# A change to a kernel

A Trainium2 kernel in raw Bass. Each change is traced through the code before it is run; then its result is given, and at the end why.

## The inputs

From the reference program:

~~~python
D_MODEL = 1024
BATCH = 1
SEQ = 256
DEPTH = 2
DEC_BATCH = 8
DEC_SEQ = 4
PAST_LEN = 2048
PAGE_SIZE = 128
RET_HEADS = 4
RET_DK = 64
RET_DV = 128
ML_HEADS = 4
ML_DH = 128
CONV_W = 4
RW_HEADS = 8
RW_DH = 64
RW_LORA_W = 64
RW_LORA_A = 64
RW_LORA_G = 128
RET_W = RET_HEADS * RET_DV
ML_W = ML_HEADS * ML_DH
RW_W = RW_HEADS * RW_DH
BRANCH_W = RET_W
N_BRANCH = 3
RW_COLS = 3 * RW_W + RW_LORA_W + RW_LORA_A + RW_LORA_G
IN_SPLITS = (RET_HEADS * RET_DK, RET_HEADS * RET_DK, RET_W, RET_W,
             ML_W, ML_W, ML_HEADS, ML_HEADS, ML_W,
             RW_COLS, N_BRANCH * D_MODEL)
RW_SPLITS = (RW_W, RW_W, RW_W, RW_LORA_W, RW_LORA_A, RW_LORA_G)
N_IN = sum(IN_SPLITS)
D_FF = 2816
N_EXPERTS = 8
TOP_K = 2
D_FF_EXPERT = 1408
N_DENSE = (DEPTH + 1) // 2
N_MOE = DEPTH // 2
CHUNK = 128
NORM_EPS = 1e-6
GN_EPS = 1e-5
RW_GN_EPS = 64e-5
ROPE_BASE = 10000.0
RW_DECAY_SCALE = 0.606531
kernel_name = 'hybrid_retention_mlstm_rwkv7_moe_step'
~~~

The reference program's inputs, by name, type and shape:

~~~text
x_prompt: float32 [1, 256, 1024]
x_sample: float32 [8, 4, 1024]
state_ret: float32 [2, 8, 4, 64, 128]
state_mlstm_C: float32 [2, 8, 4, 128, 128]
state_mlstm_n: float32 [2, 8, 4, 128]
state_mlstm_m: float32 [2, 8, 4]
state_mlstm_conv: float32 [2, 8, 3, 512]
state_rwkv: float32 [2, 8, 8, 64, 64]
state_rwkv_shift: float32 [2, 8, 1792]
norm_mix: float32 [2, 1024]
w_in: float32 [2, 1024, 7944]
ret_gn: float32 [2, 512]
ml_conv_w: float32 [2, 4, 512]
ml_conv_b: float32 [2, 512]
ml_wq: float32 [2, 4, 128, 128]
ml_wk: float32 [2, 4, 128, 128]
ml_bi: float32 [2, 4]
ml_bf: float32 [2, 4]
ml_gn: float32 [2, 512]
ml_skip: float32 [2, 512]
rw_mu: float32 [2, 1792]
rw_w0: float32 [2, 512]
rw_w2: float32 [2, 64, 512]
rw_a0: float32 [2, 512]
rw_a2: float32 [2, 64, 512]
rw_g2: float32 [2, 128, 512]
rw_kk: float32 [2, 512]
rw_ka: float32 [2, 512]
rw_rk: float32 [2, 512]
rw_gn_w: float32 [2, 512]
rw_gn_b: float32 [2, 512]
w_branch: float32 [2, 3, 512, 1024]
w_out: float32 [2, 1024, 1024]
norm_ffn: float32 [2, 1024]
ffn_w_gate: float32 [1, 1024, 2816]
ffn_w_up: float32 [1, 1024, 2816]
ffn_w_down: float32 [1, 2816, 1024]
moe_router: float32 [1, 1024, 8]
moe_w_gate: float32 [1, 8, 1024, 1408]
moe_w_up: float32 [1, 8, 1024, 1408]
moe_w_down: float32 [1, 8, 1408, 1024]
final_norm: float32 [1024]
~~~

## The kernel

This version passes the check below. Parts that the changes do not touch are left out, as marked.

~~~python
from contextlib import ExitStack
import concourse.bass as bass
import numpy as np
from concourse import mybir
F32 = mybir.dt.float32
ACT = mybir.ActivationFunctionType
ALU = mybir.AluOpType
AX_X = mybir.AxisListType.X
P = 128
DEPTH = 2
D = 1024
KT = D // P
TP, SB, ST = 256, 8, 4
# ... lines 14 to 32 left out
NC = TP // CH + 1
# ... lines 34 to 36 left out
RING = 4
# ... lines 38 to 41 left out
LEVELS = (2, 4, 8, 16, 32)
VEC = {}
_at = 0
for _n, _w in (("norm_mix", 8), ("norm_ffn", 8), ("ret_gn", 4), ("conv_w", 16), ("conv_b", 4), ("ml_gn", 4),
               ("ml_skip", 4), ("mu", 14), ("w0", 4), ("a0", 4), ("kk", 4), ("ka", 4), ("rk", 4), ("gn_w", 4),
               ("gn_b", 4), ("final", 8)):
    VEC[_n] = _at
    _at += _w
NVEC = _at
LW = {}
_at = 0
for _n, _w in (("if", KT * 8), ("wq", 512), ("wk", 512), ("lora", 512), ("g2", 512), ("router", KT * NE)):
    LW[_n] = _at
    _at += _w
# ... lines 56 to 69 stand in the diff
    def put(name, a):
        a = np.asarray(a, np.float32)
        c[:a.shape[0], CON[name]:CON[name] + a.shape[1]] = a
    put("ident", np.eye(P))
    put("ones", np.ones((P, P)))
    half = DK // 2
    other = r // DK * DK + (r % DK + half) % DK
    put("swap", (other[:, None] == r[None, :]))
    put("cent128", np.eye(P) - 1.0 / P)
    same = (r[:, None] // DK == r[None, :] // DK)
    put("cent64", np.eye(P) - same / DK)
    put("ones64", same)
    pos = np.concatenate([np.arange(TP), np.tile(PAST + np.arange(ST), SB)]).astype(np.float32)
    inv = (10000.0 ** (-np.arange(half, dtype=np.float64) / half)).astype(np.float32)
# ... lines 84 to 97 left out
    for name, ok in (("p", np.ones((CH, CH), bool)), ("s", blk)):
# ... lines 99 to 114 left out
    put("bmask", r[:, None] // ST == np.arange(SB)[None, :])
    put("bmask2", (r % CH)[:, None] // ST == np.arange(SB)[None, :])
    put("sel", np.repeat(np.eye(8), P, 1))
    put("eps", np.tile([NORM_EPS, GN_EPS, RW_GN_EPS], (P, 1)))
# ... lines 119 to 130 left out
for _n, _w in (("tri", 128), ("iota", MAXB * MB), ("iotac", MAXB), ("first", PLAN_N), ("more", (MAXB - 1) * NE),
               ("rank", MAXEXTRA * (MAXB - 1) * NE), ("expert", MAXEXTRA * (MAXB - 1) * NE),
               ("block", MAXEXTRA * (MAXB - 1) * NE)):
    PC[_n] = _at
    _at += _w
# ... lines 136 to 163 left out
    def __init__(self, sem, per_layer=1):
        self.sem, self.per = sem, per_layer
# ... lines 166 to 169 left out
        self.sem, self.whole, self.offset = whole.sem, whole, offset
    def __call__(self, layer, k=1):
        return self.whole(layer, self.offset + k)
class Turns:
    def __init__(self):
        self.turn, self.used = 0, [0] * RING
    def take(self):
        s = self.turn % RING
# ... lines 178 to 183 left out
    def loop(self, i, turns, padded=0):
        inner = Turns()
        inner.turn = self.turn
        per = [0] * RING
        for k in range(turns):
            per[(self.turn + k) % RING] += 1
        inner.used = [self.used[s] + i * per[s] for s in range(RING)]
        return inner
    def after(self, passes, turns, padded=0):
        for k in range(turns):
            self.used[(self.turn + k) % RING] += passes
        self.turn += passes * (turns + padded)
GROUPS = ([("mx", j) for j in range(4)] + [("mi", 0), ("mf", 0)] + [("mv", j) for j in range(6)] +
          [("rq", j) for j in range(2)] + [("rk", j) for j in range(2)] + [("rv", j) for j in range(6)] +
          [("mo", j) for j in range(4)] + [("rg", j) for j in range(4)] + [("zrw", j) for j in range(ZT)])
# ... lines 199 to 205 stand in the diff
    first = 0
    for name, n in PLACES:
        if name == place:
            return [u for u in range(NEARLY_DONE) if first < PRODUCTS * u + product <= first + n]
        first += n
    return []
def through(kind):
    return 1 + max(n for n, g in enumerate(GROUPS) if g[0] == kind)
def piece_of(kind, j):
    if kind in ("mi", "mf"):
        return None, 0, False
    if kind in ("mv", "rv"):
        return j // 3, j % 3, j % 3 == 2
# ... lines 219 to 222 left out
def build(nc, a, o):
    with ExitStack() as ctx:
        def sb(name, shape):
            return ctx.enter_context(nc.sbuf_tensor(name, shape, F32))
        def sig(name, per_layer=1):
            return Signal(ctx.enter_context(nc.semaphore(name)), per_layer)
# ... lines 229 to 231 left out
        ring = sb("ring", [P, RING, SLOT])
        lw = sb("lw", [P, NLW])
        vec = sb("vec", [P, DEPTH, NVEC])
        con = sb("con", [P, NCON])
# ... lines 236 to 261 left out
        def C(name, w, rows=P, off=0):
            return con[0:rows, CON[name] + off:CON[name] + off + w]
        def V(l, name, j=0):
            return vec[:, l, VEC[name] + j:VEC[name] + j + 1]
# ... lines 266 to 339 left out
        pick_out = at(13272, T)
        yg = at(13560, D)
        comb, posb = at(14600, NE, T), at(16904, NE, T)
        pcon = at(19208, NPC)
        lg, top, gt, eq, cum, ex, posn = (at(20100 + 24 * k, 3, NE) for k in range(7))
        cnt, cnt2 = at(20270, 3), at(20274, 3)
        crow, prow = at(20300, T), at(20600, T)
        slots_n = (MAXB - 1) * NE
        need, rank = at(20900, slots_n), at(20916, slots_n)
        hits, hits2 = at(20940, MAXEXTRA, slots_n), at(21020, MAXEXTRA, slots_n)
        draft = at(21100, PLAN_N)
        plan = ctx.enter_context(nc.sbuf_tensor("plan", [1, PLAN_N], mybir.dt.int32))
        def PCON(name, w, rows=P, off=0):
# ... lines 353 to 359 stand in the diff
        nm_sq, nm_ms, nm_root, nm_xn = sig("nm_sq", 8), sig("nm_ms"), sig("nm_root"), sig("nm_xn", 8)
        proj, evac = sig("proj", NPROJ), sig("evac", NG)
        pads = sig("pads")
        conv_acc, xc_ok = sig("conv_acc"), sig("xc_ok")
        gate_v, gate_s = sig("gate_rows_vector", 2), sig("gate_rows_scalar", 3)
        u_abs, lf_ok = Part(gate_v, 0), Part(gate_v, 1)
        u_exp, gr_ok, er_ok = Part(gate_s, 0), Part(gate_s, 1), Part(gate_s, 2)
        ml_col, ml_colv = sig("ml_col"), sig("ml_colv")
        mqk_p, mqk_e, kdec_ok = sig("mqk_p", 11), sig("mqk_e", 11), sig("kdec_ok")
        ml_bc, ml_wl, ml_ex, ml_pw = sig("ml_bc", 4), sig("ml_wl", 4), sig("ml_ex", 4), sig("ml_pw", 4)
        ml_s = sig("ml_scores", 4)
        ml_nd, ml_ad, ml_h = sig("ml_nd", 4), sig("ml_ad", 4), sig("ml_h", 4)
        ml_cp, ml_cpe, ml_kb, ml_sc, ml_sca = sig("ml_cp"), sig("ml_cpe"), sig("ml_kb", 8), sig("ml_sc", 8), sig("ml_sca", 8)
# ... lines 373 to 392 left out
        w_cx, w_cxe, w_ct = sig("w_cx"), sig("w_cxe"), sig("w_ct")
# ... lines 394 to 404 left out
        ga_p, ga_a, ga_d = sig("gather_p"), sig("gather_a"), sig("gather_d")
        do_p, yg_a, yg_d = sig("down_p"), sig("yg_a"), sig("yg_d")
        sc_p, sc_e = sig("scatter_p"), sig("scatter_e")
        ETURNS, EPAD = FT + DSL, -(FT + DSL) % RING
        CREDIT_H, CREDIT_Y = 3, 2
        TOK = ((0, P), (P, P), (TP, TS))
        block = ctx.enter_context(nc.Block())
        @block.sync
        def _(sp):
            turns = Turns()
            def load(turns, src, width):
                s, n = turns.take()
                if not isinstance(n, int) or n > 0:
# ... lines 418 to 434 stand in the diff
                        slab = a["mix"][l, bass.ds(j * 4 + (len(EARLY) + k), 1), :, 0:12 * P]
                        load(inner, slab.rearrange("a p n -> p (a n)"), 12 * P)
                turns.after(len(UNITS) // 4, 4)
                for k in range(4):
                    load(turns, a["mix"][l, len(EARLY) + len(UNITS) + k], SLOT)
                if l == 0:
                    with sp.Fori(0, NDENSE) as e:
                        inner = turns.loop(e, FT + KT, 1)
                        for f in range(FT):
                            load(inner, a["gu"][bass.ds(e * FT + f, 1)].rearrange("a p n -> p (a n)"), SLOT)
                        for d in range(KT):
                            load(inner, a["down"][bass.ds(e * KT + d, 1)].rearrange("a p n -> p (a n)"), FT * P)
                    turns.after(NDENSE, FT + KT, 1)
# ... lines 448 to 455 left out
                sp.wait_ge(*rw_y(l))
                sp.dma_start(pcon, a["pcon"]).then_inc(ld_con.sem, 16)
                expert(0, 0)
                sp.wait_ge(*plan_ok(0))
                npass = sp.value_load(plan[0:1, PLAN_N - 1:PLAN_N], min_val=NE, max_val=NE + MAXEXTRA)
                with sp.Fori(1, npass) as i:
                    expert(i, sp.value_load(plan[0:1, bass.ds(i, 1)], min_val=0, max_val=NE - 1))
            sp.wait_ge(*nm_xn(2 * DEPTH, KT))
            sp.dma_start(o["y"], xn[:, :, :]).then_inc(st_y.sem, 16)
            sp.wait_ge(st_y.sem, 16)
        @block.tensor
        def _(pe):
# ... lines 468 to 473 left out
            def norm(n):
                for k in range(KT):
                    pe.wait_ge(*nm_sq(n, k + 1))
                    last = mm(ps[:, 0, 0:T], C("ones", P), norm_sq[:, k, :], start=(k == 0), stop=(k == KT - 1))
                last.then_inc(nm_ms.sem, 1)
            current = [None, None]
            def groups(l, first, end):
                for n in range(first, end):
# ... lines 482 to 485 left out
                    if kind in ("mi", "mf"):
                        if kind == "mi":
                            pe.wait_ge(ld_lw.sem, 16 * (l + 1))
                        off = LW["if"] + (4 if kind == "mf" else 0)
                        for k in range(KT):
                            last = mm(bank[0:NH, 0:T], lw[:, off + 8 * k:off + 8 * k + 4], xn[:, k, :],
# ... lines 492 to 494 left out
                    tokens = kind in ("mv", "rv")
# ... lines 496 to 499 left out
                    for k in range(KT):
                        if tokens:
# ... lines 502 to 506 left out
                                pe.wait_ge(*nm_xn(2 * l, k + 1))
                            w0 = 256 * k + P * part
                            last = mm(bank[:, 0:T], ring[:, s, w0:w0 + P], xn[:, k, :],
                                      start=(k == 0), stop=(k == KT - 1))
                    if is_last:
                        last.then_inc(slot_fr[s].sem, 1)
                    else:
                        last.then_inc(proj.sem, 1)
            def head_norm(q, src, sq, centre, ones):
                for j in range(4):
                    last = mm(ps[:, 4 + j, 0:T], centre, src[:, j, :], start=True, stop=True)
                    last.then_inc(hn_c.sem, 1)
                for j in range(4):
                    pe.wait_ge(hn_s.sem, 4 * q + j + 1)
# ... lines 521 to 526 stand in the diff
                        last = pe.transpose(ps[0:m, 4, 8 * i + 4 * r:8 * i + 4 * r + 4],
                                            (rows[0:NH, 0, c0:c0 + m], rows[0:NH, 3, c0:c0 + m])[r],
                                            C("ident", NH, NH))
                last.then_inc(ml_col.sem, 1)
            def mlstm_qk(l):
                pe.wait_ge(*xc_ok(l))
                for n in range(8):
                    h, which = n // 2, ("wq", "wk")[n % 2]
                    if n >= 2:
                        pe.wait_ge(*mqk_e(l, n - 1))
                    mm(ps[:, 5 + n % 2, 0:T], lw[:, LW[which] + P * h:LW[which] + P * h + P], xc[:, h, :],
                       start=True, stop=True).then_inc(mqk_p.sem, 1)
                for i, (c0, m) in enumerate(TOK):
                    pe.wait_ge(*mqk_e(l, 8 + i - 1))
                    for h in range(NH):
                        last = mm(ps[0:m, 5 + i % 2, P * h:P * h + P], xc[:, h, c0:c0 + m],
                                  lw[:, LW["wk"] + P * h:LW["wk"] + P * h + P], start=True, stop=True)
                    last.then_inc(mqk_p.sem, 1)
            def mlstm_head(l, h):
# ... lines 546 to 553 left out
                pick = con[0:NH, CON["sel"] + P * h:CON["sel"] + P * h + P]
# ... lines 555 to 562 left out
                for bank, part in ((7, "num"), (4, "den")):
                    def left(i):
                        rows_ = TOK[i][1]
                        return mvt[0:rows_, i, P * h:P * h + P] if part == "num" else C("ones", P, rows_)
# ... lines 567 to 576 left out
                    else:
                        mm(ps[:, bank, TP:T], C("ones", P), nq, start=False, stop=True,
                           skip_group_check=True).then_inc(ml_nd.sem, 1)
            def mlstm_state(l):
# ... lines 581 to 586 left out
                for h in range(NH):
                    for i in range(2):
                        last = mm(ps[:, 5, h:h + 1], mkt[:, i, P * h:P * h + P], C("ones", 1),
                                  start=(i == 0), stop=(i == 1))
                last.then_inc(ml_cp.sem, 1)
                for b in range(SB):
# ... lines 593 to 595 left out
                    for h in range(NH):
                        mm(ps[:, 6 + b % 2, P * h:P * h + P], kb[0:TS, b % 2, P * h:P * h + P],
                           mvt[0:TS, 2, P * h:P * h + P], start=True, stop=True)
                        last = mm(ps[:, 5, 8 + NH * b + h:9 + NH * b + h], kb[0:TS, b % 2, P * h:P * h + P],
                                  C("ones", 1, TS), start=True, stop=True)
# ... lines 601 to 603 left out
            def retention_rotate(l):
                pe.wait_ge(*evac(l, through("rk")))
                for j in range(4):
                    mm(ps[:, 4 + j, 0:T], C("swap", P), rqk[:, j, :], start=True, stop=True).then_inc(r_sw.sem, 1)
            def retention_keys(l):
                pe.wait_ge(*r_qr(l))
                for i, (c0, m) in enumerate(TOK):
                    for j in range(2):
                        last = pe.transpose(ps[0:m, 4 + i, P * j:P * j + P], qr[:, 2 + j, c0:c0 + m], C("ident", P))
# ... lines 613 to 664 left out
            def rwkv_prepare(l):
                pe.wait_ge(*w_thl(l))
                pe.wait_ge(*hn_y(l, 2))
                for n in range(12):
# ... lines 669 to 673 left out
                    mm(ps[:, 4 + n % 2, 0:T], lw[r, off:off + P], (lora_g if which == 2 else lora_in)[r, :],
                       start=True, stop=True).then_inc(w_lora.sem, 1)
                    if n >= 2:
                        fill(l, 1)
                pe.wait_ge(*w_lorae(l, 12))
                pe.wait_ge(*w_sq(l))
                for j in range(4):
                    mm(ps[:, 4 + j, 0:T], C("ones64", P), rw_e1[:, j, :], start=True, stop=True)\
                        .then_inc(w_ss.sem, 1)
                fill(l, 24)
                pe.wait_ge(*w_rk(l))
                pe.wait_ge(*w_ssq(l, 4))
                for j in range(4):
                    mm(ps[:, 4 + j, 0:T], C("ones64", P), rw_e2[:, j, :], start=True, stop=True)\
                        .then_inc(w_bo.sem, 1)
                fill(l, 24)
                for c in range(NC):
                    w = CH if c < NC - 1 else TS
                    for j in range(4):
                        last = pe.transpose(ps[0:w, 2 + c % 2, P * j:P * j + P], zs[:, 8 + j, CH * c:CH * c + w],
                                            C("ident", P))
# ... lines 695 to 697 left out
                fill(l, 12)
                pe.wait_ge(*w_vte(l, 5))
            def rwkv_gram(l):
                pe.wait_ge(*w_pre(l))
                for c in range(NC):
                    for p in range(2):
# ... lines 704 to 710 left out
                        if n >= 4:
                            fill(l, 1)
# ... lines 713 to 723 left out
                fill(l, 24)
            def rwkv_invert(l):
# ... lines 726 to 728 left out
                for m in range(len(LEVELS)):
# ... lines 730 to 747 left out
                    if m < len(LEVELS) - 1:
                        for q in range(5):
                            pe.wait_ge(*w_pe(l, 3 * m + q // 2 + 1))
                            for k in range(4):
                                u = 4 * q + k
                                last = pe.transpose(ps[0:CH, 2 + q, P * k:P * k + P], Xc[:, u, :],
                                                    C("ident", P))
                            last.then_inc(w_t.sem, 1)
            def rwkv_tokens(l):
                fill(l, 2)
                pe.wait_ge(*w_pe(l, 15))
                for c in range(NC):
                    for j in range(NP4):
                        last = pe.transpose(ps[:, 2 + c, P * j:P * j + P], BK[:, j, c, :], C("ident", P))
                    last.then_inc(w_bt.sem, 1)
            def head_cols(h):
                return slice(CH * h, CH * h + CH)
            def sample_old_state(l, j0):
                if j0 == 0:
                    pe.wait_ge(ld_rw.sem, 16 * (l + 1))
                for j in (j0, j0 + 1):
                    for b in range(SB):
# ... lines 770 to 777 stand in the diff
                    pe.wait_ge(*w_xt(l, 2))
                    pe.wait_ge(*w_bte(l, 5))
                    pe.wait_ge(*w_sz(l))
                for h in range(2 * NP4):
                    j, p = h // 2, h % 2
                    last = mm(ps[0:CH, 2, head_cols(h)], G[:, c, p, P * j:P * j + CH], UV[:, c, head_cols(h)],
                              start=(h == 0), stop=False, skip_group_check=True)
                if not sample:
                    if c > 0:
                        pe.wait_ge(*w_su(l, c))
                    for j in range(NP4):
                        last = mm(ps[0:CH, 2, P * j:P * j + P], KR[:, j, c, 0:CH], Sbd[:, j, :], start=False,
                                  stop=(j == NP4 - 1), skip_group_check=True)
                last.then_inc(w_r.sem, 1)
# ... lines 792 to 794 left out
                if sample:
                    pe.wait_ge(*w_cxe(l))
                    for j in range(NP4):
                        last = pe.transpose(ps[0:TS, 7, P * j:P * j + P], CX[:, j, 0, :], C("ident", P))
# ... lines 799 to 810 left out
                if c < NC - 2:
                    fill(l, 2)
# ... lines 813 to 822 left out
                    last = mm(ps[CH * p:CH * p + CH, obank, CH * j:CH * j + CH], UV[:, c, head_cols(h)],
                              G[:, c, p, P * j + CH:P * j + P], start=(sample and h < 2), stop=True,
                              skip_group_check=True)
                last.then_inc(w_ob.sem, 1)
                if c < NC - 2:
                    fill(l, 3)
                if c == NC - 2:
                    sample_old_state(l, 2)
            def rwkv_sample_state(l):
                for b in range(SB):
                    pe.wait_ge(*w_kb(l, b + 1))
                    if b >= 2:
                        pe.wait_ge(*w_sta(l, b - 1))
                    for j in range(NP4):
# ... lines 837 to 843 stand in the diff
                              stop=(k == KT - 1))
                if k1 == KT:
                    last.then_inc(u_gate.sem, 1)
            def unit_branch(s, bank, y, k0=0, k1=4):
                for k in range(k0, k1):
                    last = mm(ps[:, bank, 0:T], ring[:, s, P * (KT + k):P * (KT + k) + P], y[:, k, :],
                              start=(k == 0), stop=(k == 3))
                if k1 == 4:
                    last.then_inc(slot_fr[s].sem, 1)
            filled = [0, 0]
            def fill(l, products):
                for _ in range(products):
                    u, k = filled[0] // PRODUCTS, filled[0] % PRODUCTS
                    if k == 0:
                        filled[1] = slab(turns)
                        if u == 0:
                            pe.wait_ge(*evac(l, NG))
                        else:
                            pe.wait_ge(*u_sig(l, u))
                    if k == KT:
                        if u % KT == 0:
                            pe.wait_ge(*hn_y(l, 1 + u // KT))
                        if u > 0:
                            pe.wait_ge(*u_add(l, u))
                    if k < KT:
                        unit_gate(l, filled[1], 0, k, k + 1)
                    else:
                        unit_branch(filled[1], 1, (y_ml, y_ret)[u // KT], k - KT, k - KT + 1)
                    filled[0] = (filled[0] + 1) % (PRODUCTS * NEARLY_DONE)
# ... lines 873 to 896 left out
                        last = mm(ps[:, 6 + d % 2, 0:T], ring[:, s, w0:w0 + P], mixed[:, k, :],
                                  start=(k == 0), stop=(k == KT - 1))
                    last.then_inc((slot_fr[s] if d % 2 else f_out).sem, 1)
            def route():
                for i, (c0, m) in enumerate(TOK):
                    for k in range(KT):
                        pe.wait_ge(*nm_xn(3, k + 1))
                        last = mm(ps[0:m, 6, NE * i:NE * i + NE], xn[:, k, c0:c0 + m],
                                  lw[:, LW["router"] + NE * k:LW["router"] + NE * k + NE],
                                  start=(k == 0), stop=(k == KT - 1))
                last.then_inc(rt_lg.sem, 1)
                for n in range(6):
                    c0, m = TOK[n // 2]
# ... lines 910 to 916 stand in the diff
                        mask = PCON("tri", m, TOK[k][1]) if k == i else C("ones", m, TOK[k][1])
                        mm(ps[0:m, 7, NE * i:NE * i + NE], mask, gt[0:TOK[k][1], k, :], start=(k == 0), stop=(k == i))
                for k, (c0, m) in enumerate(TOK):
                    last = mm(ps[0:1, 7, 32:32 + NE], C("ones", 1, m), gt[0:m, k, :], start=(k == 0), stop=(k == 2))
                last.then_inc(rt_pos.sem, 1)
                pe.wait_ge(*rt_cb(0))
                for bank, src in ((6, ex), (7, posn)):
                    for i, (c0, m) in enumerate(TOK):
                        last = pe.transpose(ps[0:NE, bank, c0:c0 + m], src[0:m, i, :], C("ident", m, m))
                last.then_inc(rt_ct.sem, 1)
            def broadcast_rows():
                pe.wait_ge(*rt_cr(0))
                for n in range(2 * NE):
# ... lines 930 to 932 left out
                    mm(ps[:, 2 * which + e % 2, 0:T], con[0:NE, CON["sel"] + P * e:CON["sel"] + P * e + P],
# ... lines 934 to 992 left out
            def feed_forward():
                with pe.Fori(0, NDENSE) as e:
# ... lines 995 to 1000 left out
                                if f == 0 and w == 0:
                                    pe.wait_ge(*nm_xn(1, k + 1))
                                w0 = P * (KT * w + k)
                                last = mm(ps[:, 2 * (f % 3) + w, 0:T], ring[:, s, w0:w0 + P], xn[:, k, :],
                                          start=(k == 0), stop=(k == KT - 1))
                            last.then_inc((slot_fr[s] if w else g_done).sem, 1)
                    for d in range(KT):
                        s = slab(inner)
                        pe.wait_ge(y_done.sem, e * KT + (d + 1))
                        for f in range(FT):
                            if d == 0:
                                pe.wait_ge(h_done.sem, e * FT + (CREDIT_H + f + 1))
                            last = mm(ps[:, 6 + d % 2, 0:T], ring[:, s, P * f:P * f + P], hid[:, f, :],
# ... lines 1014 to 1020 stand in the diff
                mlstm_columns(l)
                mlstm_qk(l)
                for h in range(NH):
                    mlstm_head(l, h)
                    groups(l, AT_HEADS + 3 * h + 2, AT_HEADS + 3 * h + 3)
                mlstm_state(l)
                pe.wait_ge(*ml_sca(l, 8))
                pe.wait_ge(*ml_cpe(l))
                pe.wait_ge(*ml_out(l))
                head_norm(3 * l, ml_o, ml_sq, C("cent128", P), C("ones", P))
                groups(l, AT_MLNORM, AT_ROTATE)
                pe.wait_ge(*hn_q(l, 4))
                retention_rotate(l)
# ... lines 1034 to 1044 left out
                head_norm(3 * l + 1, ret_o, ret_sq, C("cent128", P), C("ones", P))
                fill(l, 60)
# ... lines 1047 to 1055 left out
                head_norm(3 * l + 2, rw_o, rw_sq, C("cent64", P), C("ones64", P))
# ... lines 1057 to 1065 left out
        def _(act):
# ... lines 1067 to 1073 left out
            def norm(n, npass=None):
                if n % 2 == 1:
                    act.wait_ge(st_rw.sem, 32 * (n // 2 + 1))
                if n == 0:
                    act.wait_ge(ld_x.sem, 16)
# ... lines 1079 to 1087 left out
                A(rstd[:, :], ps[:, 0, 0:T], ACT.Sqrt, scale=1.0 / D, bias=C("eps", 1)).then_inc(nm_root.sem, 1)
            current = [None, 0, 0]
            def projections(l, first, end):
                for n in range(first, end):
# ... lines 1092 to 1094 left out
                        current[0] = (l, kind, piece)
                        current[1:] = turns.take()
                    if is_last:
                        act.wait_ge(slot_fr[current[1]].sem, current[2] + 1)
                    else:
                        act.wait_ge(*proj(l, sum(not piece_of(*g)[2] for g in GROUPS[:n + 1])))
                    src = ps[:, n % 4, 0:T]
                    if kind == "mx":
                        A(mxp[:, j, XPAD:XPAD + TP], src[:, 0:TP], ACT.Copy)
                        dst = mxp[:, j, XPAD + TP:].rearrange("p (b t) -> p b t", b=SB)[:, :, XPAD:]
                        last = A(dst, seq4(src[:, TP:T]), ACT.Copy)
                    elif kind == "zrw":
                        A(z[:, j, 1:1 + TP], src[:, 0:TP], ACT.Copy)
# ... lines 1108 to 1113 stand in the diff
                        m = TOK[part][1]
                        dst = (mvt if kind == "mv" else rvt)[0:m, part, 256 * piece:256 * piece + 256]
                        last = A(dst, ps[0:m, n % 4, 0:256], ACT.Copy)
                    elif kind in ("rq", "rk"):
                        last = A(rqk[:, j + (2 if kind == "rk" else 0), :], src, ACT.Copy,
                                 scale=1.0 if kind == "rq" else DK ** -0.5)
                    elif kind == "mo":
                        last = A(y_ml[:, j, :], src, ACT.Sigmoid)
                    else:
                        last = A(y_ret[:, j, :], src, ACT.Silu)
                    last.then_inc(evac.sem, 1)
            def head_norm(q, src, sq, n, eps):
                for j in range(4):
                    act.wait_ge(hn_x.sem, 4 * q + j + 1)
                    A(sq[:, j, :], src[:, j, :], ACT.Square).then_inc(hn_s.sem, 1)
                for j in range(4):
                    act.wait_ge(hn_v.sem, 4 * q + j + 1)
                    A(sq[:, j, :], ps[:, 4 + j, 0:T], ACT.Sqrt, scale=1.0 / n, bias=C("eps", 1, P, eps))\
# ... lines 1132 to 1209 left out
            def rwkv_invert(l):
# ... lines 1211 to 1222 left out
                unit_gates(l, "tokens")
# ... lines 1224 to 1231 left out
            def rwkv_chunks(l):
                for c in range(NC):
                    if c == NC - 1:
                        act.wait_ge(*w_cx(l))
# ... lines 1236 to 1239 left out
                    if c < NC - 1:
# ... lines 1241 to 1243 left out
                        unit_gates(l, f"chunk{c}")
                unit_gates(l, "samples")
# ... lines 1246 to 1268 left out
            def experts():
# ... lines 1270 to 1272 left out
                    act.wait_ge(xt_p.sem, n + 1)
                    m = TOK[n // 2][1]
                    A(xt[0:m, n // 2, 0:512], ps[0:m, n, :], ACT.Copy).then_inc(xt_a.sem, 1)
                gathered(0)
                for e in range(NE):
                    act.wait_ge(rt_bc.sem, 2 * e + 1)
                    A(comb[:, e, :], ps[:, e % 2, 0:T], ACT.Copy).then_inc(rt_cbe.sem, 1)
                act.wait_ge(*plan_ok(0))
                npass = act.value_load(plan[0:1, PLAN_N - 1:PLAN_N], min_val=NE, max_val=NE + MAXEXTRA)
                with act.Fori(0, npass) as i:
                    for f in range(FT):
                        act.wait_ge(g_done.sem, i * FT + (FT * NDENSE + f + 1))
                        A(esil[:, f % 3, :], ps[:, 2 * (f % 2), 0:MB], ACT.Silu).then_inc(s_done.sem, 1)
                    gathered(i + 1)
# ... lines 1287 to 1293 stand in the diff
                act.wait_ge(*conv_acc(l))
                A(xc, xc, ACT.Silu).then_inc(xc_ok.sem, 1)
                projections(l, AT_CONV, AT_GATES)
                mlstm_gates(l)
                projections(l, AT_KEYS, AT_HEADS)
                mlstm_qk(l)
                for h in range(NH):
                    mlstm_head(l, h)
                    projections(l, AT_HEADS + 3 * h + 2, AT_HEADS + 3 * h + 3)
                mlstm_state(l)
                projections(l, AT_STATE, AT_MLNORM)
                head_norm(3 * l, ml_o, ml_sq, P, 1)
                projections(l, AT_MLNORM, AT_RET)
                retention(l)
# ... lines 1308 to 1323 left out
        def _(dve):
# ... lines 1325 to 1343 left out
            def head_norm(q, src, sq, finish):
# ... lines 1345 to 1350 left out
                if q % 3 == 1:
                    unit_sums(q // 3, "norm", 0, 1)
                link(last)
                finish()
            def histories(l):
                dve.wait_ge(ld_hist.sem, 32 * (l + 1))
# ... lines 1357 to 1377 left out
                            last = STT(accs, ins, w, accs, MUL, ADD)
                        if k < CONV - 1:
                            link(last)
                last.then_inc(conv_acc.sem, 1)
                if l > 0:
                    dve.wait_ge(st_small.sem, 32 * l)
                dve.tensor_copy(conv_out[:, :, 0:XPAD], mxp[:, :, TP:TP + XPAD])
                src = mxp[:, :, XPAD + TP:].rearrange("p j (b t) -> p j b t", b=SB)[:, :, :, ST:]
                link(dve.tensor_copy(conv_out[:, :, XPAD:].rearrange("p j (b t) -> p j b t", b=SB), src))
                conv_out_ok(l)
            def conv_out_ok(l):
                dve.sem_inc(co_ok.sem, 1)
            def mlstm_gates(l):
# ... lines 1391 to 1396 stand in the diff
                dve.wait_ge(*u_exp(l))
                link(TT(R[1], R[1], R[2], SUB))
                link(dve.tensor_tensor_scan(R[3], C("reset_mul", T, NH), R[1], 0.0, MUL, ADD))
                link(TT(R[0], R[0], R[3], SUB))
                link(dve.tensor_tensor_scan(cum, C("reset_add", T, NH), R[0], 0.0, ADD, MAX))
                TSC(cum[:, 0:TP], cum[:, 0:TP], 0.0, None, MAX)
                m0b = end(m0[:, l, :], ST)
                link(TT(seq4(cum[:, TP:T]), seq4(cum[:, TP:T]), m0b, MAX))
                TSC(R[1], cum, -1.0, None, MUL)
                TT(R[2], R[3], cum, ADD)
                link(TT(seq4(arow[0:NH, :]), m0b, seq4(cum[:, TP:T]), SUB))
                if l > 0:
                    dve.wait_ge(st_ml.sem, 64 * l)
# ... lines 1410 to 1447 left out
            def mlstm_state(l):
                dve.wait_ge(*ml_cpe(l))
                for b in range(SB):
                    if b >= 2:
                        dve.wait_ge(*ml_sc(l, b - 1))
                    TSC(kb[0:TS, b % 2, :], mkt[0:TS, 2, :], C("bmask", 1, TS, b), None, MUL).then_inc(ml_kb.sem, 1)
# ... lines 1454 to 1472 left out
            def retention(l):
# ... lines 1474 to 1495 left out
                for b in range(SB):
                    if b >= 2:
                        dve.wait_ge(*r_ss(l, b - 1))
                    TSC(rkb[0:TS, b % 2, :], ktd[0:TS, 2, :], C("bmask", 1, TS, b), None, MUL).then_inc(r_kb.sem, 1)
# ... lines 1500 to 1514 left out
            def rwkv_prepare(l):
# ... lines 1516 to 1521 left out
                unit_sums(l, "norm", 1)
                link(TT(zs[:, :, 0:TP], z[:, :, 0:TP], z[:, :, 1:1 + TP], SUB))
                unit_sums(l, "shift", 0, 1)
                TT(zs[:, :, TP:T].rearrange("p j (b t) -> p j b t", b=SB), zq[:, :, :, 0:ST], zq[:, :, :, 1:], SUB)
                for j in range(ZT):
                    last = STT(zs[:, j, 0:TP], zs[:, j, 0:TP], V(l, "mu", j), z[:, j, 1:1 + TP], MUL, ADD)
                    if j == ZT // 2:
                        unit_sums(l, "shift", 1, 2)
# ... lines 1530 to 1539 left out
                unit_sums(l, "shift", 2)
                unit_sums(l, "lora")
# ... lines 1542 to 1549 left out
                unit_sums(l, "square", 0, 1)
# ... lines 1551 to 1553 left out
                unit_sums(l, "square", 1)
# ... lines 1555 to 1560 left out
                unit_sums(l, "bonus", 0, 1)
# ... lines 1562 to 1569 left out
                unit_sums(l, "bonus", 1)
# ... lines 1571 to 1584 left out
                unit_sums(l, "pre")
            def rwkv_gram(l):
# ... lines 1587 to 1594 left out
                unit_sums(l, "gram")
                dve.wait_ge(*w_zab(l, 2))
                for n in range(6):
# ... lines 1598 to 1600 left out
                    for c in range(c0, min(c0 + 2, NC)):
                        src = ps[r, 6 + n % 2, 256 * (c - c0):256 * (c - c0) + 256].rearrange("p (j e) -> p j e", j=4)
                        mask = con[r, CON["a_p" if c < NC - 1 else "a_s"]:][:, 0:CH]
# ... lines 1604 to 1606 left out
                for p in range(2):
                    r = slice(CH * p, CH * p + CH)
                    m0_, m0t = con[0:CH, CON["join0"]:][:, 0:CH], con[r, CON["join0t"]:][:, 0:CH]
# ... lines 1610 to 1614 left out
                    if p == 1:
                        unit_sums(l, "first", 0, 1)
                    eye = con[r, CON["ident64"]:][:, 0:CH]
# ... lines 1618 to 1621 left out
                unit_sums(l, "first", 1)
            def rwkv_invert(l):
# ... lines 1624 to 1637 left out
                unit_sums(l, "tokens")
# ... lines 1639 to 1642 left out
            def rwkv_chunks(l):
                for c in range(NC):
# ... lines 1645 to 1656 left out
                    for p in range(2):
                        r, dg = slice(CH * p, CH * p + CH), slice(CH * p, CH * p + CH)
                        src = ps[r, 4, :].rearrange("p (j e) -> p j e", j=4)[:, :, dg]
                        last = TT(Sbd[r, :, dg], Sbd[r, :, dg], src, ADD)
                    link(last)
                    for p in range(2):
                        r, dg = slice(CH * p, CH * p + CH), slice(CH * p, CH * p + CH)
                        last = TT(Sbd[r, :, dg], Sbd[r, :, dg], end(PL[r, :, c], CH), MUL)
                    last.then_inc(w_su.sem, 1)
                    unit_sums(l, f"chunk{c}")
                for b in range(SB):
                    if b >= 2:
                        dve.wait_ge(*w_st(l, b - 1))
# ... lines 1670 to 1679 stand in the diff
                link(TT(S0bd[:, b, :, :], S0bd[:, b, :, :], src, ADD))
                TT(S0bd[:, b, :, :], S0bd[:, b, :, :], end(PL[:, :, 4 + b], P), MUL).then_inc(w_sta.sem, 1)
            def rwkv_finish(l):
                for j in range(4):
                    last = STT(rw_o[:, j, :], rw_o[:, j, :], V(l, "gn_w", j), rw_sq[:, j, :], MUL, MUL)
                link(last)
                for j in range(4):
                    last = STT(rw_o[:, j, :], rw_o[:, j, :], V(l, "gn_b", j), rw_bv[:, j, :], ADD, ADD)
                last.then_inc(hn_y.sem, 1)
                dve.wait_ge(*hn_y(l, 3))
                TT(y_rw[:, :, :], rw_o, rw_g, MUL).then_inc(rw_y.sem, 1)
            def unit_sums(l, place, first=0, end=None):
                for u in units_at(place, PRODUCTS)[first:end]:
                    s, used = turns.take()
                    dve.wait_ge(*u_sig(l, u + 1))
                    dve.wait_ge(slot_fr[s].sem, used + 1)
                    g, m = gate[:, u % 2, :], mixed[:, u % KT, :]
                    TT(m if u < KT else g, ps[:, 1, 0:T], g, MUL).then_inc(u_mul.sem, 1)
                    dve.wait_ge(*u_mul(l, u + 1))
                    if u < KT:
                        dve.sem_inc(u_add.sem, 1)
                    else:
                        TT(m, m, g, ADD).then_inc(u_add.sem, 1)
# ... lines 1703 to 1831 left out
            def feed_forward():
                with dve.Fori(0, NDENSE) as e:
                    inner = turns.loop(e, FT + KT, 1)
                    for f in range(FT):
                        s, used = inner.take()
                        dve.wait_ge(s_done.sem, e * FT + (f + 1))
                        dve.wait_ge(slot_fr[s].sem, used + 1)
                        TT(hid[:, f, :], ps[:, 2 * (f % 3) + 1, 0:T], sil[:, f % 3, :], MUL).then_inc(h_done.sem, 1)
                    for d in range(KT):
                        s, used = inner.take()
                        dve.wait_ge(slot_fr[s].sem, used + 1)
                        TT(X[:, d, :], X[:, d, :], ps[:, 6 + d % 2, 0:T], ADD).then_inc(y_done.sem, 1)
                turns.after(NDENSE, FT + KT, 1)
            for k in range(3):
# ... lines 1846 to 1852 stand in the diff
                histories(l)
                conv(l)
                mlstm_gates(l)
                mlstm_keys(l)
                for h in range(NH):
                    mlstm_head(l, h)
                mlstm_state(l)
                head_norm(3 * l, ml_o, ml_sq, lambda: mlstm_finish(l))
                dve.wait_ge(*hn_y(l, 1))
                retention(l)
                head_norm(3 * l + 1, ret_o, ret_sq, lambda: retention_finish(l))
                dve.wait_ge(*hn_y(l, 2))
                rwkv_prepare(l)
# ... lines 1866 to 1878 left out
        def _(pool):
            for l in range(DEPTH):
# ... lines 1881 to 1883 left out
                pool.dma_start(hist[:, :], a["hist"][l]).then_inc(ld_hist.sem, 16)
                pool.dma_start(prev[:, :], a["prev"][l]).then_inc(ld_hist.sem, 16)
# ... lines 1886 to 1923 left out
def kernel(**inputs):
# ... lines 1925 to 1931 left out
    con, dec = shape_constants()
    arrays["con"], arrays["dec"] = con, dec
    vec = [f["norm_mix"], f["norm_ffn"], f["ret_gn"], f["ml_conv_w"].reshape(DEPTH, -1), f["ml_conv_b"], f["ml_gn"],
           f["ml_skip"], f["rw_mu"], f["rw_w0"], f["rw_a0"], f["rw_kk"], f["rw_ka"], f["rw_rk"], f["rw_gn_w"],
           f["rw_gn_b"], _np.stack([f["final_norm"]] * DEPTH)]
    arrays["vec"] = _np.concatenate([tiles(v) for v in vec], 2).transpose(1, 0, 2)
# ... lines 1938 to 1942 left out
    arrays["lw"] = _np.concatenate([
# ... lines 1944 to 2016 left out
~~~

## The check

Each version is built for the chip and then run in the instruction-level simulator with its race detector on. The run must end, and the outputs must be finite and agree with the reference within bounds. A version can fail by a data race, a semaphore race, a deadlock, NaN or inf, wrong values, a read of memory that it has not written, or a refusal by the build. The simulator fills memory that was never written with NaN and refuses most reads of bytes that still belong to an earlier tile.

## Change 1, to the kernel above

~~~diff
--- before.py
+++ after.py
@@ -56,14 +56,15 @@
 NLW = _at
 CON = {}
 _at = 0
-for _n, _w in (("ident", 128), ("ones", 128), ("swap", 128), ("cent128", 128), ("cent64", 128), ("ones64", 128),
+for _n, _w in (("ones", 128), ("eps", 3), ("ident", 128), ("swap", 128), ("cent128", 128), ("cent64", 128), ("ones64", 128),
                ("cos", T), ("sin", T), ("causal_neg", 128), ("sample_neg", TS), ("reset64", T), ("reset_mul", T),
                ("reset_add", T), ("gram_p", 128), ("gram_s", 128), ("a_p", 64), ("a_s", 64), ("ident64", 64),
                ("join0", 64), ("join0t", 64), ("joins", 5 * 64), ("kdec", 12), ("qdec", 2 * TS), ("g4", 2),
-               ("bmask", 8), ("bmask2", 8), ("sel", 1024), ("eps", 3)):
+               ("bmask", 8), ("bmask2", 8), ("sel", 1024)):
     CON[_n] = _at
     _at += _w
 NCON = _at
+CON_HEAD = CON["ident"]
 def shape_constants():
     c = np.zeros((P, NCON), np.float32)
     r = np.arange(P)
@@ -199,7 +200,7 @@
 NG = len(GROUPS)
 AT_CONV, AT_GATES, AT_KEYS, AT_HEADS, AT_STATE, AT_MLNORM, AT_ROTATE, AT_RET, AT_RSTATE = 12, 13, 15, 18, 30, 34, 36, 38, 42
 PLACES = [("norm", 24), ("shift", 36), ("lora", 10), ("square", 24), ("bonus", 24), ("pre", 12), ("gram", 6), ("first", 24),
-          ("tokens", 2)] + [(f"chunk{c}", 5) for c in range(NC - 2)] + [("samples", 15)]
+          ("tokens", 2)] + [(f"chunk{c}", 5) for c in range(NC - 2)] + [(f"chunk{NC - 2}", 4), ("samples", 11)]
 PRODUCTS = KT + 4
 assert sum(n for _, n in PLACES) == PRODUCTS * NEARLY_DONE, sum(n for _, n in PLACES)
 def units_at(place, product):
@@ -353,7 +354,7 @@
             return pcon[0:rows, PC[name] + off:PC[name] + off + w]
         slot_ld = [sig(f"slot_loaded{s}") for s in range(RING)]
         slot_fr = [sig(f"slab_used{s}") for s in range(RING)]
-        ld_con, ld_x, ld_lw, ld_hist = sig("ld_con"), sig("ld_x"), sig("ld_lw"), sig("ld_hist")
+        ld_head, ld_con, ld_x, ld_lw, ld_hist = sig("ld_head"), sig("ld_con"), sig("ld_x"), sig("ld_lw"), sig("ld_hist")
         ld_c0, ld_n0, ld_ret, ld_rw = sig("ld_c0"), sig("ld_n0"), sig("ld_ret"), sig("ld_rw")
         st_ml, st_small, st_ret, st_rw, st_y = sig("st_ml"), sig("st_small"), sig("st_ret"), sig("st_rw"), sig("st_y")
         dch, ach, gch = sig("vector_chain"), sig("scalar_chain"), sig("pool_chain")
@@ -418,17 +419,20 @@
                     sp.wait_ge(slot_fr[s].sem, n)
                 sp.dma_start(ring[:, s, 0:width], src).then_inc(slot_ld[s].sem, 16)
             sp.dma_start(X[:, :, :], a["x"]).then_inc(ld_x.sem, 16)
-            sp.dma_start(con[:, :], a["con"]).then_inc(ld_con.sem, 16)
-            sp.dma_start(vec[:, :, :], a["vec"]).then_inc(ld_con.sem, 16)
+            sp.dma_start(con[:, 0:CON_HEAD], a["con"][:, 0:CON_HEAD]).then_inc(ld_head.sem, 16)
+            sp.dma_start(vec[:, :, :], a["vec"]).then_inc(ld_head.sem, 16)
             sp.dma_start(gate_bias[:, :, :], a["bias"]).then_inc(ld_con.sem, 16)
             sp.dma_start(m0[:, :, :], a["m0"]).then_inc(ld_con.sem, 16)
             for l in range(DEPTH):
                 if l > 0:
                     sp.wait_ge(*x_mix(l - 1, 8))
                     sp.wait_ge(*nm_xn(2 * l - 1, KT))
-                sp.dma_start(lw[:, :], a["lw"][l]).then_inc(ld_lw.sem, 16)
                 for k in range(len(EARLY)):
                     load(turns, a["mix"][l, k], SLOT)
+                    if k == 1:
+                        sp.dma_start(lw[:, :], a["lw"][l]).then_inc(ld_lw.sem, 16)
+                    if l == 0 and k == RING - 1:
+                        sp.dma_start(con[:, CON_HEAD:], a["con"][:, CON_HEAD:]).then_inc(ld_con.sem, 16)
                 with sp.Fori(0, len(UNITS) // 4) as j:
                     inner = turns.loop(j, 4)
                     for k in range(4):
@@ -521,6 +525,7 @@
                     pe.wait_ge(hn_x.sem, 4 * q + j + 1)
                     mm(ps[:, 4 + j, 0:T], ones, sq[:, j, :], start=True, stop=True).then_inc(hn_v.sem, 1)
             def mlstm_columns(l):
+                pe.wait_ge(ld_con.sem, 48)
                 pe.wait_ge(*gr_ok(l))
                 for i, (c0, m) in enumerate(TOK):
                     for r in range(2):
@@ -770,8 +775,9 @@
                         dst = ps[:, 7, :].rearrange("p (j q n) -> p j q n", j=8, q=2)[:, j, :, ST * b:ST * b + ST]
                         src = KR[:, j, NC - 1, :].rearrange("p (q n) -> p q n", q=2)[:, :, ST * b:ST * b + ST]
                         last = mm(dst, S0bd[:, b, j, :], src, start=True, stop=True)
-                if j0 == 2:
-                    last.then_inc(w_cx.sem, 1)
+                    if j == 3:
+                        last.then_inc(w_cx.sem, 1)
+                    fill(l, 1)
             def rwkv_chunk(l, c):
                 sample = c == NC - 1
                 if c == 0:
@@ -837,7 +843,7 @@
                         last = mm(ps[:, 3 + b % 2, P * j:P * j + P], KBm[b % 2][:, P * j:P * j + P],
                                   UV[:, NC - 1, P * j:P * j + P], start=True, stop=True)
                     last.then_inc(w_st.sem, 1)
-                    fill(l, 2 if b < SB - 1 else 1)
+                    fill(l, 2 if b < 3 else 1)
             def unit_gate(l, s, bank, k0, k1):
                 for k in range(k0, k1):
                     last = mm(ps[:, bank, 0:T], ring[:, s, P * k:P * k + P], xn[:, k, :], start=(k == 0),
@@ -910,7 +916,7 @@
                     for k in range(4):
                         last = pe.transpose(ps[0:m, n, P * k:P * k + P], xn[:, 4 * (n % 2) + k, c0:c0 + m], C("ident", P))
                     last.then_inc(xt_p.sem, 1)
-                pe.wait_ge(ld_con.sem, 80)
+                pe.wait_ge(ld_con.sem, 64)
                 pe.wait_ge(*rt_sel(0))
                 for i, (c0, m) in enumerate(TOK):
                     for k in range(i + 1):
@@ -1014,7 +1020,7 @@
                                       start=(f == 0), stop=(f == FT - 1))
                         last.then_inc(slot_fr[s].sem, 1)
                 turns.after(NDENSE, FT + KT, 1)
-            pe.wait_ge(ld_con.sem, 64)
+            pe.wait_ge(ld_head.sem, 32)
             for l in range(DEPTH):
                 norm(2 * l)
                 groups(l, 0, AT_HEADS)
@@ -1108,6 +1114,7 @@
                         dst = z[:, j, 1 + TP:].rearrange("p (b t) -> p b t", b=SB)[:, :, 1:]
                         last = A(dst, seq4(src[:, TP:T]), ACT.Copy)
                     elif kind in ("mi", "mf"):
+                        act.wait_ge(ld_con.sem, 48)
                         w = 0 if kind == "mi" else 1
                         last = A(rows[0:NH, w, :], src[0:NH, :], ACT.Identity, bias=gate_bias[:, l, w:w + 1])
                     elif kind in ("mv", "rv"):
@@ -1287,7 +1294,7 @@
                     act.wait_ge(do_p.sem, i + 1)
                     A(yg[:, 0:512], ps[:, 6, :], ACT.Copy).then_inc(yg_a.sem, 1)
                 return npass
-            act.wait_ge(ld_con.sem, 64)
+            act.wait_ge(ld_head.sem, 32)
             for l in range(DEPTH):
                 norm(2 * l)
                 projections(l, 0, AT_CONV)
@@ -1391,6 +1398,7 @@
                 R = [rows[0:NH, k, :] for k in range(4)]
                 cum = gate_rows[0:NH, 0, :]
                 dve.wait_ge(*evac(l, 6))
+                dve.wait_ge(ld_con.sem, 48)
                 link(TSC(R[2], R[1], -1.0, None, MUL))
                 link(TT(R[2], R[2], R[1], MAX))
                 TSC(R[1], R[1], 0.0, None, MIN).then_inc(u_abs.sem, 1)
@@ -1670,10 +1678,8 @@
                     TSC(KBm[b % 2], BKt[:, NC - 1, :], C("bmask2", 1, P, b), None, MUL).then_inc(w_kb.sem, 1)
                     if b > 0:
                         rwkv_update(l, b - 1)
-                    if b == 2:
-                        unit_sums(l, "samples", 0, 1)
                 rwkv_update(l, SB - 1)
-                unit_sums(l, "samples", 1)
+                unit_sums(l, "samples")
             def rwkv_update(l, b):
                 dve.wait_ge(*w_st(l, b + 1))
                 src = ps[:, 3 + b % 2, :].rearrange("p (j e) -> p j e", j=4)
@@ -1846,7 +1852,7 @@
                 dve.sem_inc(h_done.sem, 1)
             for k in range(2):
                 dve.sem_inc(y_done.sem, 1)
-            dve.wait_ge(ld_con.sem, 64)
+            dve.wait_ge(ld_head.sem, 32)
             for l in range(DEPTH):
                 turns.pass_over(len(EARLY))
                 norm(2 * l)
~~~

### Trace

1. Hunks, in order.
- CON: "ones" moves to 0 and "eps" to 128; "ident" starts at 131; CON_HEAD = 131.
- PLACES: ("chunk3", 4) is added and "samples" becomes 11.
- New semaphore ld_head.
- SP: con is split into a head and a tail; vec goes to ld_head; lw is issued after load k == 1; the con tail after k == 3 in layer 0.
- mlstm_columns: wait ld_con 48.
- sample_old_state: w_cx increment moved, plus fill(l, 1) per j.
- rwkv_sample_state: fill counts.
- Expert wait 80 → 64.
- PE, ACT and DVE start waits become ld_head 32; ld_con 48 waits are added in ACT "mi"/"mf" and DVE mlstm_gates.
- DVE: the sum at b == 2 is removed and the samples sums are merged.

2. Constant layout. `put` writes at `CON[name]`, and `C`, `con[r, CON["a_p"]...]` and `CON["sel"] + P * h` all read by name. Does any slice run off the end now that "sel" is last? The largest, e = 7, ends at CON["sel"] + 1024 = NCON. The three eps columns sit at 128..130, inside 0:131. Offsets are multiples of 4 bytes for fp32, which is the element alignment the Trainium skill's SBUF page asks for.

3. Semaphore totals. ld_head receives con head 16 + vec 16 = 32. ld_con receives bias 16 + m0 16 + con tail 16 = 48, then pcon 16 = 64. Two or three DMAs share one semaphore, and the skill's DMA page warns that an intermediate value says nothing about which DMA landed. Here each wait asks for the whole sum of what can be in flight: 32 needs both, 48 needs all three. Could pcon lift ld_con to 48 early? It is issued behind `sp.wait_ge(*rw_y(l))`, which follows engines that already waited for 48. The 64 wait on PE needs all four.

4. Who reads con, gate_bias or m0 before ld_con 48?
- PE: `norm` reads only "ones", in the head. `groups(l, 0, AT_HEADS)` reads ring, xn and lw in the printed lines. Next is mlstm_columns, whose first line is `pe.wait_ge(ld_con.sem, 48)` before `C("ident", NH, NH)`.
- ACT: `norm` uses `C("eps", 1)`, in the head. The "mx" branch reads no constant; "mi" waits for 48 before `gate_bias`.
- DVE: norm and conv use vec, which is under ld_head; the printed conv lines use no con. mlstm_gates waits for 48 before "reset_mul", "reset_add" and m0.
- Pool's printed opening has no ld_con wait; the rest of it, and parts of histories and conv, are left out.
Head readers and the tail DMA touch different columns, 0..130 and 131 up.

5. SP order, layer 0. RING is 4, so loads k = 0..3 take slots 0..3 with n = 0 and no wait. lw goes after k = 1, the con tail after k = 3, both ahead of load 4, the first that waits for slot_fr. Can PE block at "mi" for lw with SP stuck? No, lw is already issued. Can ACT block at "mi" for ld_con with SP stuck at load 4? No, the tail precedes it.

6. SP order, layer 1. lw now follows loads 0 and 1, which may wait on slots used by layer 0. Those are freed by PE finishing earlier products, none of which needs lw of layer 1. The overwrite of lw stays behind `x_mix(l - 1, 8)` and `nm_xn(2 * l - 1, KT)`, so no reader is exposed earlier than before. The reader wait `ld_lw.sem, 16 * (l + 1)` is unchanged.

7. Fill totals. TP = 256, and the 64-column geometry (head_cols, ident64) gives CH = 64 and NC = 5. The places before the chunks sum to 24+36+10+24+24+12+6+24+2 = 162. Chunks 0..2 end at 167, 172 and 177; chunk3 at 181; samples at 192 = 12 × 16. PE side: sample_old_state(l, 2) issues two fills at c == 3; the call with j0 = 0 is in lines not printed, and the 4 in PLACES agrees with two more. Samples: 2×3 + 1×5 = 11. After 192, filled[0] wraps to 0.

8. Which sums move? `units_at(place, 12)`: product 168 (u = 13) is in chunk1; 180 (u = 14) is in chunk3, as 177 < 180 <= 181; 192 (u = 15) is in samples. DVE already calls `unit_sums(l, f"chunk{c}")`, so c = 3 now yields [14], and samples yields [15]. The order of `turns.take()` is preserved. If ACT gates at product 8, it has 176 (u = 14) in chunk2 and 188 (u = 15) in samples, both as before.

9. Does DVE deadlock in chunk3? It issues w_su, then waits for u_sig 15 and slot_fr for product 180. With the j0 = 0 call giving 178 and 179, PE reaches 180 in sample_old_state(l, 2) at j = 2. That call with j0 = 2 has no wait of its own. Product 181 starts u = 15 and waits `u_sig(l, 15)`, raised by ACT on u = 14 in chunk2. The printed PE waits between are for earlier work. No cycle appears.

10. Samples on PE: b = 0,1,2 give 182..187, b = 3 gives 188, b = 4 gives 189. Product 189 has k == KT and waits `u_add(l, 15)`, the sum of u = 14, now done by DVE before its sample loop. Thus removal of the b == 2 sum leaves no unmet wait. The final DVE sum for u = 15 needs 192, at b = 7, and PE's last wait there is `w_sta(l, 6)`, raised earlier by rwkv_update. No stall.

11. PSUM. Fill writes banks 0 and 1; sample_old_state writes bank 7 with `start=True, stop=True` on each product, so interleaving cannot break an accumulation group there. Bank 1 was already open (product 177) across chunk3 and chunk4. Bank 0 is the new case: product 181 leaves u = 15's gate sum open through chunk4. Printed chunk lines use 2, 4, 7 and `obank`; obank's value is not shown, so bank 0 being free rests on the unseen line. Overwrites of bank 0 wait for u_sig, and of bank 1 for u_add.

12. w_cx. `if j == 3: last.then_inc(w_cx.sem, 1)` is inside the j loop, after all b, so it fires once per layer, on the final bank 7 product. Matmuls complete in program order by the skill's TensorE page, so it covers j = 0..2 as well; the later fill does not touch bank 7.

13. One more semaphore is allocated from the 256 on the core, of which some are reserved; the full count cannot be formed from the printed lines.

14. Weighing: no fault follows from the printed lines. The riskiest new access is the con tail's first use, closed by the three ld_con 48 waits, together with the sum at chunk3, closed by products 178–180 issued without waiting on DVE's later work. Residual risk lies in unseen con readers, obank and the semaphore count. The forecast is a pass.

Verdict before the run: it passes the check (chance of passing: 82 in 100).

### Result

The version passed the check.

## Why change 1 passed

A near version deadlocked:

~~~text
DeadlockException: Deadlock detected!
simulate(): machine quiescent with 37 timeline(s) still parked — deadlock:
  Core 0: ACT waits for SP, SP waits for PE, PE waits for ACT.
  The program has branches, so an instruction said to be still to come may never run.
  Core 0: ACT is stuck at I-5851 (EventSemaphore, just before kernel.py:1092): ld_con (Sem109) is 48 and must be >= 64. SP I-434 (DMACopy, kernel.py:461) would add 16, but comes 125 instructions after I-64, where SP is stuck.
  Core 0: SP is stuck at I-64 (DMACopy, kernel.py:420): slab_used0 (Sem104) is 0 and must be >= 1. PE I-729 (Matmult, 
~~~

From that version to this one:

~~~diff
--- before.py
+++ after.py
@@ -1115,4 +1115,5 @@
                         last = A(dst, seq4(src[:, TP:T]), ACT.Copy)
                     elif kind in ("mi", "mf"):
+                        act.wait_ge(ld_con.sem, 48)
                         w = 0 if kind == "mi" else 1
                         last = A(rows[0:NH, w, :], src[0:NH, :], ACT.Identity, bias=gate_bias[:, l, w:w + 1])
@@ -1294,5 +1295,5 @@
                     A(yg[:, 0:512], ps[:, 6, :], ACT.Copy).then_inc(yg_a.sem, 1)
                 return npass
-            act.wait_ge(ld_con.sem, 64)
+            act.wait_ge(ld_head.sem, 32)
             for l in range(DEPTH):
                 norm(2 * l)
@@ -1398,4 +1399,5 @@
                 cum = gate_rows[0:NH, 0, :]
                 dve.wait_ge(*evac(l, 6))
+                dve.wait_ge(ld_con.sem, 48)
                 link(TSC(R[2], R[1], -1.0, None, MUL))
                 link(TT(R[2], R[2], R[1], MAX))
@@ -1677,8 +1679,6 @@
                     if b > 0:
                         rwkv_update(l, b - 1)
-                    if b == 2:
-                        unit_sums(l, "samples", 0, 1)
                 rwkv_update(l, SB - 1)
-                unit_sums(l, "samples", 1)
+                unit_sums(l, "samples")
             def rwkv_update(l, b):
                 dve.wait_ge(*w_st(l, b + 1))
@@ -1853,5 +1853,5 @@
             for k in range(2):
                 dve.sem_inc(y_done.sem, 1)
-            dve.wait_ge(ld_con.sem, 64)
+            dve.wait_ge(ld_head.sem, 32)
             for l in range(DEPTH):
                 turns.pass_over(len(EARLY))
~~~

The riskiest point is the split of the load counts. `ld_head` collects two DMAs, con head and `vec`, so 32. `ld_con` collects bias, `m0` and the con tail, so 48, and reaches 64 only with `pcon`, which SP issues after `sp.wait_ge(*rw_y(l))`. The start waits therefore cannot ask `ld_con` for 64; here they are `act.wait_ge(ld_head.sem, 32)` and `dve.wait_ge(ld_head.sem, 32)`. The first ACT and DVE users of the late data among the printed lines, "mi"/"mf" and `mlstm_gates`, carry `wait_ge(ld_con.sem, 48)`. SP issues the con tail after load k = 3, before the first load that needs a freed slot.

The near version kept `act.wait_ge(ld_con.sem, 64)` at the start. Its message shows the result: `ld_con` "is 48 and must be >= 64", the next 16 come from SP I-434, and SP is parked at I-64 for `slab_used0`, which PE I-729 would raise while PE waits for ACT. DVE kept the same unreachable wait; by the same count it too would stop there, though the printed message names only ACT.

In the kernel before the change 64 was reachable, because con, `vec`, bias and `m0` all incremented `ld_con` before the loop. The deciding rule comes from the code's counts and the message: a wait's value must be reachable from increments that do not depend on the waiter getting past that wait.

The trace in hindsight. The forecast was right. Step 3 decided it: 32 on `ld_head`, 48 on `ld_con`, and 64 only with `pcon`; step 5 added that the con tail precedes load 4. Recounted: 162, 167, 172, 177, 181 and 192 hold, as do product 180 in chunk3 and 189 at b = 4.

Step 7 took CH and the j0 = 0 call as inferred, step 4 left part of the DVE and Pool lines unread, step 11 left `obank` unseen, and step 13 had no semaphore total. The pass settles these for the build and simulator only; a chip was not run.

To carry over. When a load is split or moved between semaphores, recount what each wait on the old semaphore can still reach before its waiter runs, and give the first reader of the late data its own wait.
